# A change to a kernel

A Trainium2 kernel in Tile. Each change is traced through the code before it is run; then its result is given, and at the end why.

## The inputs

From the reference program:

~~~python
D_MODEL = 1024
BATCH = 1
SEQ = 512
DEPTH = 1
CHUNK = 64
Q_BLOCK = 128
D_A = D_MODEL // 2
N_A = 64
H_A = D_A // N_A
LORA_W = max(32, int(round(1.8 * D_A ** 0.5 / 32)) * 32)
LORA_A = max(32, int(round(1.8 * D_A ** 0.5 / 32)) * 32)
LORA_G = max(32, int(round(0.6 * D_A ** 0.8 / 32)) * 32)
LNX_EPS = 64e-5
D_B = D_MODEL // 2
HD_B = 64
H_B = D_B // HD_B
D_FF = ((8 * D_MODEL // 3 + 255) // 256) * 256
RMS_EPS = 1e-6
SHIFT_COLS = 3 * D_A + LORA_W + LORA_A + LORA_G
FOX_COLS = 3 * D_B + H_B
IN_COLS = SHIFT_COLS + FOX_COLS + 2 * D_MODEL
kernel_name = "rwkv7_fox_gated_macaron_block"
_drawn_inputs = setup_inputs
def setup_inputs(seed: int = 0) -> dict:
    key = jax.random.key(seed)
    ks = jax.random.split(key, 28)
    L = DEPTH
    f32 = jnp.float32
    def nrm(k, shape, scale):
        return jax.random.normal(k, shape, f32) * scale
    def gain(k, shape):
        return 1.0 + 0.05 * jax.random.normal(k, shape, f32)
    return {
        "x": nrm(ks[0], (BATCH, SEQ, D_MODEL), 1.0),
        "ffn1_norm": gain(ks[1], (L, D_MODEL)),
        "ffn1_w1": nrm(ks[2], (L, D_MODEL, D_FF), D_MODEL ** -0.5),
        "ffn1_w3": nrm(ks[3], (L, D_MODEL, D_FF), D_MODEL ** -0.5),
        "ffn1_w2": nrm(ks[4], (L, D_FF, D_MODEL), D_FF ** -0.5),
        "mix_norm": gain(ks[5], (L, D_MODEL)),
        "w_in": nrm(ks[6], (L, D_MODEL, IN_COLS), D_MODEL ** -0.5),
        "shift_mu": jax.random.uniform(ks[7], (L, SHIFT_COLS), f32),
        "rwkv_w0": jax.random.uniform(ks[8], (L, D_A), f32, -6.5, -1.5),
        "rwkv_w_up": nrm(ks[9], (L, LORA_W, D_A), 0.5 * LORA_W ** -0.5),
        "rwkv_a0": nrm(ks[10], (L, D_A), 0.1),
        "rwkv_a_up": nrm(ks[11], (L, LORA_A, D_A), LORA_A ** -0.5),
        "rwkv_g_up": nrm(ks[12], (L, LORA_G, D_A), LORA_G ** -0.5),
        "rwkv_k_k": 0.85 + 0.05 * jax.random.normal(ks[13], (L, D_A), f32),
        "rwkv_k_a": gain(ks[14], (L, D_A)),
        "rwkv_r_k": nrm(ks[15], (L, H_A, N_A), 0.1),
        "rwkv_lnx_g": gain(ks[16], (L, D_A)),
        "rwkv_lnx_b": nrm(ks[17], (L, D_A), 0.02),
        "rwkv_proj": nrm(ks[18], (L, D_A, D_MODEL), D_A ** -0.5),
        "fox_f_bias": 2.0 + 0.5 * jax.random.normal(ks[19], (L, H_B), f32),
        "fox_q_norm": gain(ks[20], (L, HD_B)),
        "fox_k_norm": gain(ks[21], (L, HD_B)),
        "fox_proj": nrm(ks[22], (L, D_B, D_MODEL), D_B ** -0.5),
        "w_out": nrm(ks[23], (L, D_MODEL, D_MODEL), D_MODEL ** -0.5),
        "ffn2_norm": gain(ks[24], (L, D_MODEL)),
        "ffn2_w1": nrm(ks[25], (L, D_MODEL, D_FF), D_MODEL ** -0.5),
        "ffn2_w3": nrm(ks[26], (L, D_MODEL, D_FF), D_MODEL ** -0.5),
        "ffn2_w2": nrm(ks[27], (L, D_FF, D_MODEL), D_FF ** -0.5),
        "final_norm": gain(jax.random.fold_in(key, 99), (D_MODEL,)),
    }
def setup_inputs(seed=0):
    import zlib
    import numpy as np
    out = dict(_drawn_inputs(seed))
    spreads = {}
    factors = {'rwkv_w_up': 8.0,
     'rwkv_a0': 5.371,
     'rwkv_k_k': 4.188,
     'rwkv_k_a': 3.855,
     'rwkv_lnx_g': 4.191,
     'rwkv_lnx_b': 8.0,
     'fox_q_norm': 7.86,
     'fox_k_norm': 8.0,
     'ffn2_norm': 3.047}
    for name, (base, spread) in spreads.items():
        noise = np.random.default_rng([zlib.crc32(name.encode()), seed]).standard_normal(out[name].shape)
        drawn = base * np.exp(spread * noise) if base else spread * noise
        out[name] = __import__('jax').numpy.asarray(drawn.astype(out[name].dtype))
    for name, factor in factors.items():
        out[name] = (out[name] * factor).astype(out[name].dtype)
    return out
~~~

## The kernel

This version passes the check below. Parts that the changes do not touch are left out, as marked.

~~~python
import math
from contextlib import ExitStack
import concourse.bass as bass
import concourse.tile as tile
from concourse import mybir
from concourse.masks import make_identity
from concourse._compat import with_exitstack
F32 = mybir.dt.float32
F32R = mybir.dt.float32r
BF16 = mybir.dt.bfloat16
AF = mybir.ActivationFunctionType
ALU = mybir.AluOpType
AX = mybir.AxisListType
PSUM = bass.MemoryType.PSUM
DRAM = bass.MemoryType.DRAM
P = 128
T = 512
D = 1024
KD = D // P
# ... lines 20 to 22 left out
NP = DA // P
C = 32
# ... lines 25 to 36 left out
COL_Q = COL_W + 160
COL_KF = COL_Q + 512
COL_VF = COL_KF + 512
COL_F = COL_VF + 512
COL_GA = COL_F + 8
COL_GB = COL_GA + D
@with_exitstack
def kernel_body(
# ... lines 45 to 47 left out
    rwkv_lnx_g, rwkv_lnx_b, rwkv_proj, fox_f_bias, fox_q_norm, fox_k_norm, fox_proj,
    w_out, ffn2_norm, ffn2_w1, ffn2_w3, ffn2_w2, final_norm, out,
):
    nc = tc.nc
    class Queued:
        def __init__(q, eng, on=True):
            q.eng, q.last, q.on = eng, None, on
        def __getattr__(q, name):
            do = getattr(q.eng, name)
            def call(*a, **kw):
                with tc.issue_after(q.last.ins) if q.last else ExitStack():
                    q.last = do(*a, **kw)
                return q.last
# ... lines 61 to 63 left out
    def written(on):
        for e in (dve, act, pe):
            e.on, e.last = on, None
    cp = ctx.enter_context(tc.tile_pool(name="cp", bufs=1))
    xp = ctx.enter_context(tc.tile_pool(name="xp", bufs=1))
# ... lines 69 to 71 left out
    pr = ctx.enter_context(tc.tile_pool(name="pr", bufs=3, space=PSUM))
    pf = ctx.enter_context(tc.tile_pool(name="pf", bufs=3, space=PSUM))
    dp = ctx.enter_context(tc.tile_pool(name="dp", bufs=1, space=DRAM))
    def bank(name, pool_=None):
        pool_ = pool_ or pm
        return pool_.tile([P, T], F32, tag="b", name=name)
# ... lines 78 to 86 left out
    bonesr = cp.tile([P, P], F32R, name="bonesr")
    bones = bonesr[:].bitcast(F32)
# ... lines 89 to 91 left out
    center = cp.tile([P, P], F32R, name="center")
    dve.scalar_tensor_tensor(center[:], bones, -1.0 / 64, ident[:], op0=ALU.mult, op1=ALU.add)
    epsr = cp.tile([P, 1], F32, name="epsr")
    dve.memset(epsr[:], RMS_EPS)
    epsl = cp.tile([P, 1], F32, name="epsl")
    dve.memset(epsl[:], LNX_EPS)
# ... lines 98 to 102 left out
    def load_raw(aps, kt, n):
        raw = wp.tile([P, kt, n], F32, tag="raw", name="raw", bufs=3)
        for c0, src in aps:
            loads.append(nc.sync.dma_start(raw[:, :, c0:c0 + src.shape[1]],
                                           src.rearrange("(k p) c -> p k c", p=P)))
        return raw
    def split_w(raw, kt, n, eng=None, hi_eng=None):
        hi = wp.tile([P, kt, n], F32R, tag="whi", name="whi", bufs=2)
        lo = wp.tile([P, kt, n], F32R, tag="wlo", name="wlo", bufs=2)
        (hi_eng or act).copy(hi[:], raw[:])
        (eng or dve).tensor_tensor(lo[:], raw[:], hi[:].bitcast(F32), op=ALU.subtract)
        return hi, lo
    def load_w(aps, kt, n, eng=None):
        return split_w(load_raw(aps, kt, n), kt, n, eng)
    def mm3(ps, whi, wlo, xhi, xlo, first, last, onto=False):
        pe.matmul(ps, whi, xhi, start=first, stop=False, skip_group_check=onto)
        pe.matmul(ps, whi, xlo, start=False, stop=False, skip_group_check=onto)
        return pe.matmul(ps, wlo, xhi, start=False, stop=last, skip_group_check=onto)
    def ln_act(out, in_, **kw):
# ... lines 122 to 131 stand in the diff
        cast = act.copy(dst_hi, src) if hi_eng == "act" else dve.tensor_copy(dst_hi, src)
        dve.tensor_tensor(dst_lo, src, dst_hi.bitcast(F32), op=ALU.subtract)
        return cast
    def f32(ap):
        return ap.bitcast(F32)
    edge = ctx.enter_context(tc.tile_pool(name="edge", bufs=1, side="right"))
    edge.tile([P, 48], F32, name="edge")
    xctx = ExitStack()
    rtp = xctx.enter_context(tc.tile_pool(name="xr1", bufs=1, side="right"))
    xQ = [rtp.tile([P, 4, T], F32, name=f"xT{c}") for c in range(KD // 4)]
    xT = [xQ[c // 4][:, c % 4] for c in range(KD)]
    pairs = {}
    def pair(n, c, turn=0):
        if c % 2 == 0:
            tag = f"x{n}{(c // 2 + turn) % 4}"
            pairs[n, c // 2] = xp.tile([P, 2, T], F32R, tag=tag, name=f"x{n}{c}")
        return pairs[n, c // 2][:, c % 2]
    class Norm:
        def __init__(s, gain, turn=0):
            s.hi, s.lo, s.gain, s.n, s.place = [None] * KD, [None] * KD, gain, 0, turn
            s.acc = None
            s.rstd = None
        def scale(s, c, eng=None, src=None):
            g = pc(s.gain + c)
            src = xT[c][:] if src is None else src
            hi, lo = pair("h", c, s.place), pair("l", c, s.place)
            if eng is act:
                high = act.activation(hi[:], src, AF.Copy, scale=g)
            else:
                high = dve.tensor_scalar(hi[:], src, g, None, op0=ALU.mult)
            low = dve.scalar_tensor_tensor(lo[:], src, g, hi[:].bitcast(F32),
                                           op0=ALU.mult, op1=ALU.subtract)
            s.hi[c], s.lo[c] = hi, lo
            return high, low
        def square(s, c, eng=None, src=None):
            src = xT[c][:] if src is None else src
            if s.n == 0:
                s.acc = xp.tile([P, T], F32, tag="acc", name="acc", bufs=2)
                act.activation(s.acc[:], src, AF.Square)
            else:
                sq = tmp("sq")
                act.activation(sq[:], src, AF.Square)
                if s.n < KD - 1:
                    s.tail = (eng or pool).tensor_tensor(s.acc[:], s.acc[:], sq[:], op=ALU.add)
                else:
                    s.last = sq
            s.n += 1
        def add(s, c):
            s.scale(c)
            s.square(c)
        def parts(s, a=act, v=dve):
            if s.last is not None:
                v.tensor_tensor(s.acc[:], s.acc[:], s.last[:], op=ALU.add)
            s.sum = tmp("shi", dt=F32R), tmp("slo", dt=F32R)
            a.copy(s.sum[0][:], s.acc[:])
            v.tensor_tensor(s.sum[1][:], s.acc[:], f32(s.sum[0][:]), op=ALU.subtract)
        def cols(s, ps, whi, wlo, m, holes=(), ks=range(KD), begin=True, end=True):
            mms = []
            for k in ks:
                with tc.issue_after(holes.pop(0).ins) if holes else ExitStack():
                    mms.append(mm3(ps, whi[:, k, 0:m], wlo[:, k, 0:m], s.hi[k][:], s.lo[k][:],
                                   begin and k == ks[0], end and k == ks[-1]))
            return mms
# ... lines 195 to 199 left out
    tc.keep_in_program_order(act.preload_act_table_set("natural_log_exp_and_others"))
    warm = bank("warm", pf)
    for _ in range(5):
        pe.matmul(warm[:, 0:P], ones, ones, start=True, stop=True)
    gtp = bank("gtp", pr)
# ... lines 205 to 207 left out
    with tc.tile_pool(name="x0", bufs=1) as x0:
# ... lines 209 to 212 left out
        fhi, flo = [[x0.tile([P, KD, P], F32R, name=f"fw{n}{i}") for i in range(2)] for n in ("hi", "lo")]
        first = [bank(f"f{i}") for i in range(2)]
# ... lines 215 to 225 left out
        def turn(c):
            xps[c] = bank("xtp", (pr, pf)[c % 2])
            for b in range(NB):
                qpe.transpose(xps[c][:, b * P:(b + 1) * P], xin[c][:, b, :], ident[:])
        def x_hi(c):
            nrm.hi[c] = pair("h", c)
            from_ = xps[c][:]
            if c % 2:
                qact.activation(nrm.hi[c][:], from_, AF.Copy, scale=pc(PAR_FFN1 + c))
            else:
                qdve.tensor_scalar(nrm.hi[c][:], from_, pc(PAR_FFN1 + c), None, op0=ALU.mult)
        def x_lo(c):
            nrm.lo[c] = pair("l", c)
            from_ = xps[c][:]
            qdve.scalar_tensor_tensor(nrm.lo[c][:], from_, pc(PAR_FFN1 + c), f32(nrm.hi[c][:]),
                                      op0=ALU.mult, op1=ALU.subtract)
        def x_copy(c):
            qact.copy(xT[c][:], xps[c][:])
        def w_hi(i, h):
            k = slice(*HEAD[h])
            qact.copy(fhi[i][:, k], fraw[i][:, k])
        def w_lo(i, h):
            k = slice(*HEAD[h])
            qdve.tensor_tensor(flo[i][:, k], fraw[i][:, k], f32(fhi[i][:, k]), op=ALU.subtract)
        def mul(i, c, which=(0, 1, 2)):
            for n in which:
                w_, x_ = ((fhi, nrm.hi), (fhi, nrm.lo), (flo, nrm.hi))[n]
                qpe.matmul(first[i][:], w_[i][:, c, :], x_[c][:], start=c == 0 and n == 0, stop=c == KD - 1 and n == 2)
        def square(c):
            if c == 0:
                nrm.acc = xp.tile([P, T], F32, tag="acc", name="acc", bufs=2)
                qact.activation(nrm.acc[:], xT[c][:], AF.Square)
            else:
                nrm.last = tmp("sq")
                qact.activation(nrm.last[:], xT[c][:], AF.Square)
        def add():
            qdve.tensor_tensor(nrm.acc[:], nrm.acc[:], nrm.last[:], op=ALU.add)
# ... lines 263 to 292 left out
        for c in range(2, KD):
# ... lines 294 to 303 left out
            elif c < 6:
                square(c - 2 if c == 2 else c - 3)
                if c > 2:
                    add()
            elif c == 6:
                second = [split_w(load_raw([(0, ffn1_w1[0][:, P:2 * P])], KD, P), KD, P, qdve, hi_eng=qact)]
# ... lines 310 to 314 left out
        for c in range(3, KD):
            square(c)
            add()
        nrm.last = None
        raw = load_raw([(0, ffn1_w3[0][:, P:2 * P])], KD, P)
        hi, lo = [wp.tile([P, KD, P], F32R, tag=tag, name=tag, bufs=2) for tag in ("whi", "wlo")]
        qact.copy(hi[:], raw[:])
        qdve.tensor_tensor(lo[:], raw[:], f32(hi[:]), op=ALU.subtract)
        nrm.parts(qact, qdve)
        second.append((hi, lo))
# ... lines 325 to 344 left out
        rows = xp.tile([PAR_N, P], F32, tag="rstd", name="rows")
# ... lines 346 to 367 left out
    KH, TH, LO, HI = KF // 2, T // 2, slice(0, D // 2), slice(D // 2, D)
    BLOCKS, EARLY = (KF - 2) // 4, 2
    class Seven:
# ... lines 371 to 378 left out
        def second(s, g):
            d = s.lo[g][:, :, TH:]
            dve.tensor_tensor(d, d, s.hi[g][:, :, TH:], op=ALU.subtract)
# ... lines 382 to 402 left out
        def load(s, n, g):
            r, c, more = PARTS[n]
            src = s.rows(r, g)[:, :, (LO, HI)[c]]
# ... lines 406 to 414 left out
        def out(s, ps, b, cols, by):
            o = s.O[b][:, cols]
            s.summed = dve.scalar_tensor_tensor(o, ps, by, o, op0=ALU.mult, op1=ALU.add)
# ... lines 418 to 420 left out
        def run(s):
            tc.keep_in_program_order(act.preload_act_table_set("natural_log_exp_and_others"))
            X, Y, Z, V = s.banks
            def mm(ps, n, i, k, fresh, cols=slice(0, T)):
                qh, ql = [t[:, k % 4, i * P:(i + 1) * P] for t in s.q[n % 2][k // 4]]
                wh, wl = [t[:, k % 2, cols] for t in s.slots[k // 2]]
# ... lines 427 to 491 left out
    class Wide:
# ... lines 493 to 519 left out
        def block(s, b, n, h):
            r, c, more = PARTS[n]
            k0, c0 = (4 * r + 2 * h) * P, (2 + 4 * b) * P
# ... lines 523 to 526 left out
        def add(s, to, b, n, h):
# ... lines 528 to 603 left out
        def turn(s, fs, half):
# ... lines 605 to 609 left out
            for f in fs:
                cols = slice(half * TH, (half + 1) * TH)
# ... lines 612 to 619 left out
        def finish(s, m):
# ... lines 621 to 633 left out
            def scaled(to, func):
                for i in range(2):
                    act.activation(to[i], X[i][:], func, scale=s.rc[:, i:i + 1])
# ... lines 637 to 665 left out
        def gate(s, m):
            b, n = s.order[m]
            if n == 6 and b >= EARLY:
                for t in s.p[b]:
                    act.activation(t, t, AF.Silu)
# ... lines 671 to 674 left out
        def gated(s, j):
            h, t = s.seven.hidden(j), s.sa[j]
            act.activation(t, t, AF.Silu)
            dve.tensor_tensor(h, h, t, op=ALU.mult)
        def unit(s, ps, w, ks=range(KD)):
# ... lines 680 to 688 left out
        def root(s):
# ... lines 690 to 692 left out
            nrm.rstd = xp.tile([P, T], F32, tag="rstd", name="rstd")
# ... lines 694 to 702 left out
        def blocks(s, pa, pb, more):
# ... lines 704 to 721 left out
            for m, (b, n) in enumerate(s.order):
                apart = n == 4 and (b < EARLY or b == end)
                early = m < 2 * EARLY
                ps = s.X[b % 2] if n in (0, 2, 3, 5) or early else s.X[(b + 1) % 2] if n == 6 or apart else s.Y[b % 2]
                onto = n in (2, 3, 5) or (n == 6 and early) or (n == 4 and not apart)
                last = m + 2 >= len(s.order)
                if last:
                    sv.slots += s.ring[2 * m % 4:2 * m % 4 + 2]
                for h in range(2):
                    wh, wl = s.ring[(2 * m + h) % 4]
# ... lines 732 to 776 left out
    mix = Norm(PAR_MIX, 2)
# ... lines 778 to 815 left out
        act.activation(rc, rc, AF.Ln, bias=epsr[:, 0:1], scale=1.0 / D)
        act.activation(rc, rc, AF.Exp, scale=-0.5)
# ... lines 818 to 821 left out
    def spread_root(dg, behind):
        ps = bank("rows", pr)
        with tc.issue_after(behind.ins):
            pe.matmul(ps[:], ones, dg[:], start=True, stop=True)
        mix.rstd = xp.tile([P, T], F32, tag="rstd", name="rstd")
# ... lines 827 to 836 left out
    with tc.tile_pool(name="hp", bufs=1) as hp:
# ... lines 838 to 845 left out
        pe.last, dve.last, act.last = qpe.last, qdve.last, qact.last
# ... lines 847 to 863 left out
    def win(c0, n=P):
        return [(0, W[:, c0:c0 + n])]
    nrm2 = Norm(PAR_FFN2)
    with ExitStack() as mx:
        rp = mx.enter_context(tc.tile_pool(name="rp", bufs=1))
        holes = []
# ... lines 870 to 894 left out
        mms = mix.cols(psa[0:72, :], *wa, 72, [seven1.turned] * 2, ks=(4, 5), end=False)
        tail(seven1, mms[-1])
        mms = mix.cols(psa[0:72, :], *wa, 72, [seven1.turned] * 2, ks=(6, 7), begin=False, end=False)
        mms = mix.cols(psg[0:96, :], *wg, 96, [mms[-1]] * 4, ks=range(4, KD), end=False)
        mms = mix.cols(psa[0:72, :], *wa, 72, [mms[-1]] * 4, ks=range(4), begin=False)
        mms = mix.cols(psg[0:96, :], *wg, 96, [mms[-1]] * 4, ks=range(4), begin=False)
# ... lines 901 to 919 left out
        lg = tmp("lg")
        lgsave = dp.tile([96, T], F32, name="lgsave")
        fz = la
        def normed(ps, rows=P):
            u = tmp("u")
            dve.tensor_tensor(u[0:rows, :], ps[0:rows, :], mix.rstd[0:rows, :], op=ALU.mult)
            return u
# ... lines 927 to 935 left out
        act.on, act.last = True, None
        ready[2 * DA] = load_w(win(2 * DA), KD, P)
        lw, lx = [codes[:, i] for i in range(2)]
        act.copy(lw[q0], la[q0, :])
        act.copy(lw[q2], la[q0, :])
        dve.tensor_tensor(lw[q1], la[q0, :], f32(lw[q0]), op=ALU.subtract)
        act.copy(lx[q1], la[q1, :])
        act.copy(lx[q0], la[q1, :])
        dve.tensor_tensor(lx[q2], la[q1, :], f32(lx[q1]), op=ALU.subtract)
# ... lines 945 to 948 left out
        for o, c0, mu in ((spare[2], DA, 4), (spare[3], 0, 0)):
            ps = bank("pk", pf)
            spread = mix.cols(ps[:], *ready.pop(c0), P)
            shifted(o, normed(ps), P, PAR_MU + mu)
        za = []
        for p in range(NP):
            za.append((zslots[2 * p], zslots[2 * p + 1]))
            for i, (w_, x_, par0, o) in enumerate(((uw, lw, PAR_W0, zslots[2 * p]), (ux, lx, PAR_A0, zslots[2 * p + 1]))):
                ps = bank("pz", (pr, pf)[i])
                with tc.issue_after(spread[2 * p + i].ins):
                    pe.matmul(ps[:], w_[0:96, p * P:(p + 1) * P], x_[0:96, :], start=True, stop=True)
                tc.keep_in_program_order(act.activation(o, ps[:], AF.Sigmoid, bias=pc(par0 + p)))
        logs = tc.keep_in_program_order(act.preload_act_table_set("natural_log_exp_and_others"))
        xctx.close()
        fctx = ExitStack()
        vtp = fctx.enter_context(tc.tile_pool(name="vtp", bufs=1, side="right"))
        pctx = ExitStack()
        t2 = pctx.enter_context(tc.tile_pool(name="t2", bufs=1, side="right"))
        cmask = t2.tile([P, T], F32, name="cmask")
# ... lines 968 to 972 left out
        V4 = rp.tile([P, NP, T], F32, name="V4", tag="V4")
        vs = [V4[:, p] for p in range(NP)]
# ... lines 975 to 977 left out
        def prep(name, p, n=T):
            if p % 2 == 0:
                return alt[name]
            t = t2.tile([P, n], F32, name=name, tag=name)
            return t[:]
        def work(name, dt=F32):
            late = name in ("kka", "rk", "bon")
            return t2.tile([P, T], dt, name=name, tag="sb" if late else "sa", bufs=3 if late else 5)
        def column(c0, p, o, mu):
            ps = bank("pk")
            mms = mix.cols(ps[:], *(ready.pop(c0 + p * P, None) or load_w(win(c0 + p * P), KD, P)), P)
            u = t2.tile([P, T], F32, name="u", tag="u", bufs=3)
            dve.tensor_tensor(u[:], ps[:], mix.rstd[:], op=ALU.mult)
            shifted(o, u, P, PAR_MU + mu + p)
            return mms
        gsave = dp.tile([2 * KD, P, T], F32, name="gsave")
        class Columns:
            def __init__(s, name, at):
                s.ps = bank(name)
                s.w = load_w(win(at), KD, P)
            def go(s, ks=range(KD), behind=()):
                s.mms = mix.cols(s.ps[:], *s.w, P, [behind] if behind else [], ks, ks[0] == 0, ks[-1] == KD - 1)
                return s.mms[-1]
        class Gate(Columns):
            def __init__(s, m):
                s.m = m
                super().__init__("pgt", COL_GA + m * P)
            def out(s, plain=False):
                g = xp.tile([P, T], F32, tag="acc", name="gs", bufs=2)
                if plain:
                    dve.tensor_copy(g[:], s.ps[:])
                elif s.m < NP:
                    dve.tensor_tensor(g[:], s.ps[:], mix.rstd[:], op=ALU.mult)
                else:
                    act.copy(g[:], s.ps[:])
                nc.gpsimd.dma_start(gsave[s.m], g[:])
        def plain_gate(m):
            gate = Gate(m)
            gate.go()
            gate.out()
            return gate.mms
        after = []
        def step(p):
            if p % 3 == 0:
                k, r = spare[2], spare[3]
            else:
                k, r = [t2.tile([P, T], F32, name=f"{n}{p}")[:] for n in "kr"]
            v = vs[p]
# ... lines 1026 to 1030 left out
            act.activation(kk[:], k[:], AF.Copy, scale=pc(PAR_KK + p))
            sq = work("ksq")
            act.activation(sq[:], kk[:], AF.Square)
            hi, lo = work("khi", F32R), work("klo", F32R)
            split(hi[:], lo[:], sq[:])
            t = work("kt")
            act.activation(t[:], a[:], AF.Identity, bias=nka[:, p:p + 1], scale=pc(PAR_KA + p))
            dve.scalar_tensor_tensor(k[:], t[:], 1.0, k[:], op0=ALU.add, op1=ALU.mult)
            with tc.issue_after(after[-1].ins) if after else ExitStack():
                dve.tensor_tensor_scan(cz[:], cmask[:], cz[:], initial=0.0, op0=ALU.mult, op1=ALU.add)
# ... lines 1041 to 1043 left out
            with tc.issue_after(logs.ins):
                act.activation(Pi[:], cz[:], AF.Exp, scale=DEC)
                act.activation(Pp[:, :, 1:C + 1], ch(cz), AF.Exp, scale=-DEC)
            pool.tensor_copy(PC[:, p, :], Pp[:, :, C])
            after.append(dve.tensor_tensor(BK[:, :, 1, :], ch(k), ch(Pi), op=ALU.mult))
            mms = column(0, p, r, 0) if p else spread
            ps = bank("pn", pf)
            with tc.issue_after(mms[2].ins):
                pe.matmul(ps[:], bonesr[:], hi[:], start=True, stop=False)
                pe.matmul(ps[:], bonesr[:], lo[:], start=False, stop=True)
            rn = work("krn")
            act.activation(rn[:], ps[:], AF.Relu, bias=tiny[:, 1:2])
            with tc.issue_after(logs.ins):
                act.activation(rn[:], rn[:], AF.Ln, bias=tiny[:, 0:1])
            act.activation(rn[:], rn[:], AF.Exp, scale=-0.5)
            dve.tensor_tensor(kk[:], kk[:], rn[:], op=ALU.mult)
# ... lines 1060 to 1070 left out
            mms = plain_gate(p)
            gps = [pr.tile([P, 8, 2, C], F32, tag="b", name="gp") for _ in range(2)]
            for a_ in range(2):
                with tc.issue_after(mms[5].ins):
# ... lines 1075 to 1096 left out
            ps = bank("pn", pr)
            hi, lo = work("rhi", F32R), work("rlo", F32R)
            split(hi[:], lo[:], rk[:])
            with tc.issue_after(gm.ins):
                pe.matmul(ps[:], bonesr[:], hi[:], start=True, stop=False)
                pe.matmul(ps[:], bonesr[:], lo[:], start=False, stop=True)
            bon = work("bon")
            dve.tensor_tensor(bon[:], ps[:], v[:], op=ALU.mult)
            act.activation(bon[:], bon[:], AF.Identity, bias=pc(PAR_LB + p))
# ... lines 1106 to 1109 left out
        t2 = fctx.enter_context(tc.tile_pool(name="fx", bufs=1, side="right"))
# ... lines 1111 to 1113 left out
        TT = t2.tile([P, 2 * T], F32, tag="pt", name="TT")
# ... lines 1115 to 1117 left out
        prod = t2.tile([P, C * C // 4], F32, name="prod", tag="tr", bufs=2)
        for t in range(C - 1):
            n, m = t + 1, C - 1 - t
            pv = prod[:, 0:n * m].rearrange("p (a b) -> p a b", b=m)
            dve.tensor_tensor(pv, TT[:, 0:n, t:t + 1].broadcast_to([P, n, m]),
                              Lu[:, t, n:C].unsqueeze(1).broadcast_to([P, n, m]), op=ALU.mult)
            inv = dve.tensor_tensor(TT[:, 0:n, n:C], TT[:, 0:n, n:C], pv, op=ALU.add)
        tw = nc.scalar.dma_start(Td[:], TT)
        Tb = Tall[:].rearrange("p (a c t) -> p a c t", a=2, c=NC)
        tv = Td[:].rearrange("(q i u) s t -> q i s u t", q=2, i=2)
        for i in range(2):
            for q in range(2):
                o = i * 64 + q * C
                nc.gpsimd.dma_start(
                    Tb[o:o + C].rearrange("p a c t -> p (a c) t")[:, :, q * C:(q + 1) * C], tv[q, i])
        def heads():
            return [(p, q) for p in range(NP) for q in range(2)]
        def half(q):
# ... lines 1136 to 1150 stand in the diff
                c0, s.par0 = ((COL_Q, PAR_Q), (COL_KF, PAR_K))[n]
                s.o = t2.tile([P, T], F32, name=f"qk{c0}{p}", tag=f"qk{c0}{p}")
                s.at = c0 + p * P
            def weights(s):
                super().__init__("pq", s.at)
            def load(s, holes=()):
                s.weights()
                mix.cols(s.ps[:], *s.w, P, holes)
            def out(s):
                dve.tensor_tensor(s.o[:], s.ps[:], mix.rstd[:], op=ALU.mult)
            def high(s):
                s.hi = s.part(0) if s.part else tmp("shi", dt=F32R)
                act.copy(s.hi[:], s.sq[:])
            def square(s):
                s.sq = tmp("qsq")
                act.activation(s.sq[:], s.o[:], AF.Square)
            def sum(s, behind=None):
                lo = s.part(1) if s.part else tmp("slo", dt=F32R)
                dve.tensor_tensor(lo[:], s.sq[:], f32(s.hi[:]), op=ALU.subtract)
                s.ps = bank("pq2", pf)
                with tc.issue_after(behind.ins) if behind else ExitStack():
                    for i, part in enumerate((s.hi, lo)):
                        last = pe.matmul(s.ps[:], bonesr[:], part[:], start=i == 0, stop=i == 1)
                return last
            def log(s):
                s.rn = tmp("qrn")
                act.activation(s.rn[:], s.ps[:], AF.Ln, bias=epsr[:, 0:1], scale=1.0 / 64)
            def root(s):
                qks["last"] = act.activation(s.rn[:], s.rn[:], AF.Exp, scale=-0.5)
            def scale(s):
                dve.scalar_tensor_tensor(s.o[:], s.o[:], pc(s.par0), s.rn[:], op0=ALU.mult, op1=ALU.mult)
# ... lines 1182 to 1185 left out
        def load_qk(p, holes=()):
            rows = [Rows(p, n) for n in range(2)]
            for r in rows:
                r.load(holes)
# ... lines 1190 to 1192 left out
            for r in rows:
                each([r], "log", "root", "scale")
            qks[p] = [r.o for r in rows]
        qks = {}
        vw = [load_w([(0, W[k0 * P:(k0 + 2) * P, COL_VF:COL_VF + 512])], 2, 512, dve) for k0 in range(0, KD, 2)]
        vt = []
        vps = [bank(f"pv{b}", q_) for b, q_ in zip(range(NB), (pm, pm, pf, pf))]
        for kg, (wh, wl) in enumerate(vw):
            for b in range(NB):
                bs = slice(b * P, (b + 1) * P)
                for k in range(2):
                    kk = kg * 2 + k
                    mm3(vps[b][:], mix.hi[kk][:, bs], mix.lo[kk][:, bs], wh[:, k, :], wl[:, k, :],
                        kk == 0, kk == KD - 1)
        for b in range(NB):
            o = vtp.tile([P, T], F32, name=f"vt{b}", tag=f"vt{b}")
            act.activation(o[:], vps[b][:], AF.Copy, scale=rc[:, b:b + 1])
            vt.append(o)
# ... lines 1211 to 1213 left out
        nf = t2.tile([P, T], F32, name="nf", tag="tr", bufs=2)
        act.activation(nf[FR, :], fz[FR, :], AF.Abs)
        act.activation(nf[FR, :], nf[FR, :], AF.Exp, scale=-1.0)
        act.activation(nf[FR, :], nf[FR, :], AF.Ln, bias=onec[FR, 0:1])
        klc = [t2.tile([P, T], F32R, name=f"klc{q}", tag=f"klc{q}") for q in range(2)]
# ... lines 1219 to 1222 left out
        for r in (a0, b0):
            r.load()
            act.copy(r.o[:], r.ps[:])
        a1.load()
        b1.weights()
        at = b1.go(range(2))
        written(True)
        dve.last, pe.last = inv, at
        for r in (a0, b0):
            dve.tensor_tensor(r.o[:], r.o[:], mix.rstd[:], op=ALU.mult)
        dve.scalar_tensor_tensor(nf[FR, :], fz[FR, :], 0.0, nf[FR, :], op0=ALU.min, op1=ALU.subtract)
# ... lines 1234 to 1236 left out
        dve.tensor_tensor_scan(fz[FR, :], ones[FR, 0:1].broadcast_to([8, T]), nf[FR, :], initial=0.0, op0=ALU.mult, op1=ALU.subtract)
# ... lines 1238 to 1250 left out
        a0.scale()
        each((b0,), "log", "root", "scale")
# ... lines 1253 to 1255 left out
        a1.scale()
        b1.high()
        rooted = act.last
        at = ahead.go(range(7))
        gate_out, ahead = ahead.out, ahead.go(range(7, KD), b1.sum(at))
        for q in range(2):
            o = (1 - q) * 64
            dve.tensor_tensor(klc[q][o + 32:o + 40, :], fz[FR, :], f32(klc[0][FR, :]), op=ALU.subtract)
        each((b1,), "log", "root")
        gate_out(True)
        last = dve.last
        written(False)
        with tc.issue_after(last.ins):
            b1.scale()
        for p in range(2):
            qks[p] = [r.o for r in rows[2 * p:2 * p + 2]]
# ... lines 1272 to 1280 left out
        def stage(c, behind=None):
            late = ExitStack()
            if behind:
                late.enter_context(tc.issue_after(behind.ins))
            vp = pr.tile([P, NP, 2, 64], F32, tag="b", name="vp")
            for p in range(NP):
                pe.transpose(vp[0:64, p].rearrange("p a b -> p (a b)"), vs[p][:, c * C:(c + 2) * C], ident[:])
            bp = pr.tile([P, NP, 2, 64], F32, tag="b", name="bp")
# ... lines 1289 to 1292 left out
            for j in range(2):
                Rj, Dj = Rs[(c + j) % 4], Ds[(c + j) % 4]
                for q in range(2):
                    o = 32 + (1 - q) * 64
                    act.copy(Rj[o:o + 32, :, q, :], vp[j * C:(j + 1) * C, :, q, :])
                    act.copy(Dj[half(1 - q), :, q, :], bp[half(j), :, q, :])
        stage(0)
        read = []
        for c in range(NC):
            R, Rn, Dt = Rs[c % 4], Rs[(c + 1) % 4], Ds[c % 4]
            cs = slice(c * C, (c + 1) * C)
            xps = pr.tile([P, 2, 64], F32, tag="b", name="xps")
            for p, q in heads()[::-1]:
                o = (p // 2) * 64 + q * C
                with tc.issue_after(ahead.ins):
# ... lines 1308 to 1310 left out
            read.append(dve.tensor_copy(Xs[:], xps[:]))
            ups = pr.tile([P, 2, 64], F32, tag="b", name="ups")
            for p in range(NP):
                h = half(p // 2)
                hu = pe.matmul(ups[h, p % 2, :], Tb[h, p % 2, c, :], Xs[h, p % 2, :], start=True, stop=True)
            for i in range(2):
                act.copy(R[64:96, 2 * i:2 * i + 2, 0, :], ups[64 * i:64 * i + 32])
                act.copy(R[0:32, 2 * i:2 * i + 2, 1, :], ups[64 * i + 32:64 * i + 64])
            if c + 1 < NC:
                sps = pr.tile([P, NP, 64], F32, tag="b", name="sps")
                for p, q in heads()[::-1]:
                    hs = pe.matmul(sps[half(q), p, :], Dt[:, p, q, :], R[:, p, q, :], start=True, stop=True)
            yps = pr.tile([P, NP, C], F32, tag="b", name="yps")
            for p, q in heads()[::-1]:
                with tc.issue_after(hs.ins):
                    hy = pe.matmul(yps[half(q), p, :], R[:, p, q, :], G[p][q][:, c, 1, :], start=True, stop=True)
            if c + 1 < NC:
                for q in range(2):
                    dve.tensor_tensor(Rn[half(q), :, q, :], sps[half(q)],
                                      PC[half(q), :, c:c + 1].broadcast_to([64, NP, 64]), op=ALU.mult)
# ... lines 1331 to 1337 stand in the diff
        qb = [rp.tile([P, T], F32R, name="qb0", tag="la"), t2.tile([P, T], F32R, name="qb1", tag="qb1")]
        for p in range(NP):
            qp, kp = qks[p]
            qa = [t2.tile([P, T], F32R, tag=f"qa{q}", name=f"qa{q}") for q in range(2)]
            kb = [t2.tile([P, T], F32R, tag=f"kb{q}", name=f"kb{q}") for q in range(2)]
            for q in range(2):
                h_, g_ = half(q), half(1 - q)
                h = 2 * p + q
                with tc.issue_after(rooted.ins):
                    act.copy(qa[q][h_, :], qp[h_, :])
                    act.copy(qb[q][h_, :], qp[h_, :])
                behind = ExitStack()
                if q:
                    behind.enter_context(tc.issue_after(read[AHEAD[p]].ins))
                    if p:
                        behind.enter_context(tc.issue_after(copied[-2].ins))
                dve.tensor_copy(kb[q][h_, :], kp[h_, :])
                dve.tensor_copy(kb[q][g_, :], kp[h_, :])
                dve.tensor_copy(qb[q][g_, :], sel[g_, h:h + 1].broadcast_to([64, T]))
                if not q:
                    behind.enter_context(tc.issue_after(read[AHEAD[p]].ins))
                dve.tensor_tensor(klc[q][h_, :], kp[h_, :], f32(kb[q][h_, :]), op=ALU.subtract)
                dve.tensor_tensor(qa[q][g_, :], qp[h_, :], f32(qa[q][h_, :]), op=ALU.subtract)
                behind.close()
            mx_ = [tp.tile([P, 2 * NB], F32, tag=f"mx{q}", name=f"mx{q}", bufs=2) for q in range(2)]
            for i, bl in enumerate(((0, 1), (2,), (3,))):
                at = {b: sum(c + 1 for c in bl[:j]) * P for j, b in enumerate(bl)}
                w = sum(b + 1 for b in bl) * P
                lps, trs = [], []
                for q in range(2):
                    lp = pf.tile([P, T], F32, tag="b", name="lp")
                    lps.append(lp)
# ... lines 1370 to 1375 left out
                for q in range(2):
                    pt, mx = pts[:, q], mx_[q]
                    for b in bl:
# ... lines 1379 to 1381 left out
                        act.activation(pt[:, at[b]:at[b] + n], l, AF.Exp, bias=mb, accum_out=mx[:, NB + b:NB + b + 1])
# ... lines 1383 to 1386 left out
                        dve.tensor_scalar(v, v, mx[:, NB + b:NB + b + 1], None, op0=ALU.mult)
                for q in range(2):
                    tpp = lps[q]
                    for k in range(w // P):
                        pe.transpose(tpp[:, k * P:(k + 1) * P], pts[:, q, k * P:(k + 1) * P], ident[:])
                    tr = t2.tile([P, T], F32, tag="tr", name="tr", bufs=2)
                    act.copy(tr[:, 0:w], tpp[:, 0:w])
                    trs.append(tr)
                av = lps[1]
                for j, b in enumerate(bl):
                    for k in range(b + 1):
                        o = at[b] + k * P
                        for q in range(2):
                            h = 2 * p + q
                            pe.matmul(av[half(q), j * P:(j + 1) * P], vt[k][:, h * 64:(h + 1) * 64],
                                      trs[q][:, o:o + P], start=k == 0, stop=k == b)
                copied.append(dve.tensor_copy(qp[:, bl[0] * P:(bl[-1] + 1) * P], av[:, 0:len(bl) * P]))
# ... lines 1404 to 1464 stand in the diff
            nc.gpsimd.dma_start(slot[m], gsave[m])
            if NP <= m < NP + 3:
                with tc.issue_after(read[-1].ins):
                    dve.tensor_tensor(slot[m], slot[m], mix.rstd[:], op=ALU.mult)
        def late_tanh(m, behind):
            if m < NP + 3:
                with tc.issue_after(behind.ins):
                    act.activation(slot[m], slot[m], AF.Tanh, scale=0.5)
        for m in range(3):
            late_tanh(m, parted)
        rtp = ctx.enter_context(tc.tile_pool(name="xr2", bufs=1, side="right"))
        xS = [rtp.tile([P, 4, T], F32, name=f"xS{c}") for c in range(KD // 4)]
        xT[:] = [xS[c // 4][:, c % 4] for c in range(KD)]
        for c in range(KD):
            nc.gpsimd.dma_start(xT[c][:], xsave[c])
        ms = []
        ml = [sp.tile([P, NP, T], F32R, name="ml0", tag="Tall"), rp.tile([P, NP, T], F32R, name="ml1", tag="V4")]
        ml = [t[:, p] for t in ml for p in range(NP)]
        mh = [h[:, i] for h in [duo(f"G{p}{q}", f"mh{p}{q}", F32R) for p in (2, 3) for q in range(2)] for i in range(2)]
        for m in range(KD):
            g = slot[m]
            ps = proj(m, rwkv_proj, ya)
            dve.scalar_tensor_tensor(g, g, 1.0, ps[:], op0=ALU.add, op1=ALU.mult)
            dve.tensor_tensor(g, g, gslot[m], op=ALU.add)
            ms.append((mh[m], ml[m]))
            late_tanh(m + 3, split(*ms[m], g))
        for m in range(KD):
            wh, wl = load_w([(0, w_out[0][:, m * P:(m + 1) * P])], KD, P)
            ps = bank("pw")
            with tc.issue_after(done.ins) if m else ExitStack():
                for k in range(KD):
                    done = mm3(ps[:], wh[:, k, :], wl[:, k, :], ms[k][0], ms[k][1], k == 0, k == KD - 1)
            dve.scalar_tensor_tensor(xT[m][:], ps[:], 0.5, xT[m][:], op0=ALU.mult, op1=ALU.add)
            nrm2.add(m)
        sctx.close()
    class Last(Seven):
        PARTED = (slice(0, TH), slice(TH, T))
        def part(s, b, cols):
            s.power(b, cols, s.wide.small[0])
            nr = s.wide.small[2]
            dve.tensor_scalar(nr[:, b:b + 1], s.wide.small[0][:, b:b + 1], 1.0 / D, RMS_EPS, op0=ALU.mult, op1=ALU.add)
            o = s.O[b][:, cols]
            dve.tensor_tensor(o, o, s.fg[:, cols], op=ALU.mult)
        def whole(s, b, cols, other):
            rest, nr, r = s.wide.small[1:4]
            s.power(b, cols, rest)
            r, o, o2 = r[:, b:b + 1], s.O[b][:, cols], s.O[b][:, other]
            act.activation(r, rest[:, b:b + 1], AF.Ln, bias=nr[:, b:b + 1], scale=1.0 / D)
            act.activation(r, r, AF.Exp, scale=-0.5)
            act.activation(o2, o2, AF.Copy, scale=r)
            bs = slice(b * P, (b + 1) * P)
            nc.scalar.dma_start(out[0, bs, other], o2)
            def scaled():
                dve.scalar_tensor_tensor(o, o, r, s.fg[:, cols], op0=ALU.mult, op1=ALU.mult)
                nc.sync.dma_start(out[0, bs, cols], o)
            return scaled
# ... lines 1521 to 1529 left out
        def finished(s, i, cols):
            if i == 0:
                s.scaled = s.whole(i, LO, HI)
                return
            b, (rest, nr, r) = slice(i, i + 1), s.wide.small[1:4]
            if cols == s.parts[1]:
                rest = s.wide.small[0]
                with tc.issue_after(s.summed.ins):
                    s.scaled()
            s.power(i, cols, rest)
            if cols == s.parts[0]:
                dve.tensor_scalar(nr[:, b], rest[:, b], 1.0 / D, nr[:, b], op0=ALU.mult, op1=ALU.add)
                return
            act.activation(r[:, b], rest[:, b], AF.Ln, bias=nr[:, b], scale=1.0 / D)
            act.activation(r[:, b], r[:, b], AF.Exp, scale=-0.5)
            for j, queue in enumerate((nc.sync, nc.scalar)):
# ... lines 1546 to 1548 left out
                act.activation(o2, o2, AF.Copy, scale=r[:, b])
# ... lines 1550 to 1552 left out
    with tc.tile_pool(name="hp", bufs=1) as hp:
        hp.tile([P, 96], F32, name="lead")
        wide = Wide(hp, Last, nrm2, ffn2_w1[0], ffn2_w3[0], ffn2_w2[0], xS, osave)
        def tokens(m):
            ps = bank("ot", pf)
# ... lines 1558 to 1560 left out
            act.copy(o, ps[:])
# ... lines 1562 to 1565 left out
        ps = [bank("pa"), bank("pb", pr)]
        wide.ssum = bank("ssum", pr)
        written(True)
        ws = [split_w(raws[0], KD, P)]
        nrm2.parts()
        ws.append(split_w(raws[1], KD, P))
        act.preload_act_table_set("natural_log_exp_and_others")
        wide.unit(ps[0], ws[0])
        ws.append(split_w(raws[2], KD, P))
# ... lines 1575 to 1585 left out
        pa, pb = bank("pa", pr), bank("pb", pf)
        ws.append(split_w(raws[3], KD, P))
# ... lines 1588 to 1596 left out
_INS = ['x', 'ffn1_norm', 'ffn1_w1', 'ffn1_w3', 'ffn1_w2', 'mix_norm', 'w_in', 'shift_mu',
        'rwkv_w0', 'rwkv_w_up', 'rwkv_a0', 'rwkv_a_up', 'rwkv_g_up', 'rwkv_k_k', 'rwkv_k_a', 'rwkv_r_k',
        'rwkv_lnx_g', 'rwkv_lnx_b', 'rwkv_proj', 'fox_f_bias', 'fox_q_norm', 'fox_k_norm', 'fox_proj',
        'w_out', 'ffn2_norm', 'ffn2_w1', 'ffn2_w3', 'ffn2_w2', 'final_norm']
def kernel(**inputs):
# ... lines 1602 to 1606 left out
    for name in _INS:
        a = np.ascontiguousarray(inputs[name])
        arrays[f"in_{name}_dram"] = a
        args.append(nc.dram_tensor(f"in_{name}_dram", a.shape, mybir.dt.from_np(a.dtype), kind="ExternalInput").ap())
# ... lines 1611 to 1615 left out
~~~

## The check

Each version is built for the chip and then run in the instruction-level simulator with its race detector on. The run must end, and the outputs must be finite and agree with the reference within bounds. A version can fail by a data race, a semaphore race, a deadlock, NaN or inf, wrong values, a read of memory that it has not written, or a refusal by the build. The simulator fills memory that was never written with NaN and refuses most reads of bytes that still belong to an earlier tile. Tile gives a tile its slot at its first write; tiles of one tag take their slots in the order in which the code first writes them, while other ready work may be reordered; a deadlock over slots is found when the kernel is built.

## Change 1, to the kernel above

~~~diff
--- before.py
+++ after.py
@@ -122,10 +122,13 @@
         pre = act.preload_act_table_set("natural_log_exp_and_others")
         tc.keep_in_program_order(pre)
         tc.keep_in_program_order(act.activation(out, in_, AF.Ln, **kw))
-    def exact(ps, mat, src):
+    def parts_of(src):
         hi, lo = tmp("shi", dt=F32R), tmp("slo", dt=F32R)
         act.copy(hi[:], src)
         dve.tensor_tensor(lo[:], src, hi[:].bitcast(F32), op=ALU.subtract)
+        return hi, lo
+    def exact(ps, mat, src, parts=None):
+        hi, lo = parts or parts_of(src)
         pe.matmul(ps, mat[:], hi[:], start=True, stop=False)
         pe.matmul(ps, mat[:], lo[:], start=False, stop=True)
     def split(dst_hi, dst_lo, src, hi_eng="act"):
@@ -1136,15 +1139,20 @@
             return slice(q * 64, (q + 1) * 64)
         def gate(c0, m, g):
             ps = bank("pgt")
-            mix.cols(ps[:], *load_w(win(c0 + m * P), KD, P), P, holes)
-            dve.tensor_tensor(g, ps[:], mix.rstd[:], op=ALU.mult)
-            with tc.issue_after(qks["last"].ins):
-                qks["tanh"] = act.activation(g, g, AF.Tanh, scale=0.5)
+            mms = mix.cols(ps[:], *load_w(win(c0 + m * P), KD, P), P, holes)
+            def out():
+                dve.tensor_tensor(g, ps[:], mix.rstd[:], op=ALU.mult)
+                with tc.issue_after(qks["last"].ins):
+                    act.activation(g, g, AF.Tanh, scale=0.5)
+            return mms[-1], out
         def early(n):
             m = n + NP + 3
             g = xp.tile([P, T], F32, tag="acc", name="gs", bufs=2)
-            gate(COL_GA, m, g[:])
-            nc.sync.dma_start(gsave[m], g[:])
+            mm, scaled = gate(COL_GA, m, g[:])
+            def out():
+                scaled()
+                nc.sync.dma_start(gsave[m], g[:])
+            return mm, out
         class Rows(Columns):
             def __init__(s, p, n):
                 s.part = (lambda i: t2.tile([P, T], F32R, name=f"{'hl'[i]}{n}", tag=f"{('qa', 'kb')[n]}{i}")) if p < 2 else None
@@ -1331,7 +1339,7 @@
             holes += [hx, hx, hu, hu, hy, hy] + [hy] * (c >= NC // 2)
             if c % 2 == 0 and c + 2 < NC:
                 stage(c + 2, hy)
-            act.copy(V4[:, :, cs], yps[:])
+            filled = act.copy(V4[:, :, cs], yps[:])
         AHEAD = (1, 6, 9, 12)
         yb, copied = [], []
         pts = t2.tile([P, 2, T], F32, tag="pt", name="pts")
@@ -1404,61 +1412,105 @@
                 if p == 0 and i < 2:
                     load_qk(i + 2, holes)
                 elif 3 * p + i < 3 * NP - 1:
-                    early(3 * p - 2 + i)
+                    gate_mm, gate_out = early(3 * p - 2 + i)
+                    if 3 * p + i < 3 * NP - 2:
+                        gate_out()
             yb.append(qp)
-        def proj(m, wt, y):
-            wh, wl = load_w([(0, wt[0][:, m * P:(m + 1) * P])], NP, P)
+        def part_y(p, home):
+            l = t2.tile([P, T], F32R, name=f"yl{p}", tag=f"qk{COL_KF}{p}")
+            split(home[:], l[:], yb[p][:])
+            return home[:], l[:]
+        ybs = [part_y(p, t2.tile([P, T], F32R, name=f"yh{p}", tag=("qa0", "qa1", "kb0")[p])) for p in range(NP - 1)]
+        def proj_w(m, wt):
+            return load_w([(0, wt[0][:, m * P:(m + 1) * P])], NP, P)
+        def proj(m, wt, y, w=None):
+            wh, wl = w or proj_w(m, wt)
             ps = bank("ppj")
             for k in range(NP):
                 mm3(ps[:], wh[:, k, :], wl[:, k, :], y[k][0], y[k][1], k == 0, k == NP - 1)
             return ps
         def halves(tiles):
             return [t[:, i * 8:(i + 1) * 8].rearrange("p c a t -> p (c a t)") for t in tiles for i in range(2)]
-        with tc.issue_after(qks["tanh"].ins):
-            logs = act.preload_act_table_set("natural_log_exp_and_others")
         gslot = halves([g for gg in G for g in gg])
         tslot = [Tall[:, i * T:(i + 1) * T] for i in range(4)]
         ya = [duo(f"BK{p}", f"ya{p}", F32R) for p in range(NP)]
         ya = [[t[:, i] for i in range(2)] for t in ya]
-        gup = gslot[10]
+        gup, lg, bons = gslot[10], gslot[11], gslot[12:16]
         nc.sync.dma_start(gup[0:96, :], rwkv_g_up[0])
-        lg = gslot[11]
         nc.sync.dma_start(lg[0:96, :], lgsave[:])
-        bons = gslot[12:16]
         for p in range(NP):
             nc.sync.dma_start(bons[p], bsave[p])
-        for p in range(NP):
-            y = vs[p]
-            yc = bank("yc", pr)
-            if p < 2:
-                pe.matmul(yc[:], f32(center[:]), y, start=True, stop=True)
+        for m in range(KD):
+            nc.gpsimd.dma_start(gslot[m], gsave[KD + m])
+        ybs.append(part_y(NP - 1, vtp.tile([P, T], F32R, name="yh3", tag="vt3")))
+        fws = [proj_w(0, fox_proj)]
+        ycs, sqs, pgs, pus, parts = [None] * NP, [None] * NP, [None] * NP, [None] * NP, {}
+        gl = [t2.tile([P, T], F32R, name=f"gl{i}", tag=tag) for i, tag in enumerate(("kb1", "klc0", "klc1", "qb1"))]
+        def first(p):
+            ycs[p] = bank("yc", pr)
+            if p < NP - 1:
+                pe.matmul(ycs[p][:], f32(center[:]), vs[p], start=True, stop=True)
             else:
-                exact(yc[:], center, y)
-            sq = gslot[8 + p % 2]
-            act.activation(sq, yc[:], AF.Square)
-            ps = bank("pg", pf)
-            exact(ps[:], bonesr, sq)
+                exact(ycs[p][:], center, None, parts["y"])
+        def squared(p):
+            sqs[p] = gslot[8 + p % 2]
+            act.activation(sqs[p], ycs[p][:], AF.Square)
+        def second(p):
+            pgs[p] = bank("pg", pf)
+            exact(pgs[p][:], bonesr, None, parts[p])
+            pus[p] = bank("pg", pf)
+            mm = [(gl[0], gl[2]), (gl[0], gl[3]), (gl[1], gl[2])]
+            for i, (g_, l_) in enumerate(mm):
+                pe.matmul(pus[p][:], g_[0:96, p * P:(p + 1) * P], l_[0:96, :], start=i == 0, stop=i == 2)
+        def logs(p):
             rn = tslot[p]
-            with tc.issue_after(logs.ins):
-                act.activation(rn, ps[:], AF.Ln, bias=epsl[:, 0:1], scale=1.0 / 64)
-                act.activation(rn, rn, AF.Exp, scale=-0.5)
-            dve.tensor_tensor(y, yc[:], rn, op=ALU.mult)
+            act.activation(rn, pgs[p][:], AF.Ln, bias=epsl[:, 0:1], scale=1.0 / 64)
+            act.activation(rn, rn, AF.Exp, scale=-0.5)
+        def normed(p):
+            rn, y = tslot[p], vs[p]
+            dve.tensor_tensor(y, ycs[p][:], rn, op=ALU.mult)
             dve.scalar_tensor_tensor(y, y, pc(PAR_LG + p), bons[p], op0=ALU.mult, op1=ALU.add)
-            ps = bank("pg", pf)
-            pe.matmul(ps[:], gup[0:96, p * P:(p + 1) * P], lg[0:96, :], start=True, stop=True)
-            dve.tensor_tensor(y, y, ps[:], op=ALU.mult)
-            parted = split(*ya[p], y)
-        ybs = []
-        for p in range(NP):
-            o = vtp.tile([P, T], F32R, name=f"yh{p}", tag=f"vt{p}")
-            l = t2.tile([P, T], F32R, name=f"yl{p}", tag=f"qk{COL_KF}{p}")
-            split(o[:], l[:], yb[p][:])
-            ybs.append((o[:], l[:]))
+            dve.tensor_tensor(y, y, pus[p][:], op=ALU.mult)
+            return split(*ya[p], y)
+        def gated(m, ps):
+            dve.scalar_tensor_tensor(gslot[m], gslot[m], 1.0, ps[:], op0=ALU.add, op1=ALU.mult)
+        def weights():
+            fws.append(proj_w(len(fws), fox_proj))
+        written(True)
+        pe.last, act.last, dve.last = gate_mm, filled, copied[-1]
+        weights()
+        gate_out()
+        for p in range(3):
+            first(p)
+        squared(0)
+        parts[0] = parts_of(sqs[0])
+        squared(1)
+        parts[1] = parts_of(sqs[1])
+        ps = proj(0, fox_proj, ybs, fws[0])
+        act.preload_act_table_set("natural_log_exp_and_others")
+        for i, src in enumerate((gup, lg)):
+            act.copy(gl[2 * i][0:96, :], src[0:96, :])
+            dve.tensor_tensor(gl[2 * i + 1][0:96, :], src[0:96, :], f32(gl[2 * i][0:96, :]), op=ALU.subtract)
         for m in range(KD):
-            g = gslot[m]
-            nc.gpsimd.dma_start(g, gsave[KD + m])
-            ps = proj(m, fox_proj, ybs)
-            dve.scalar_tensor_tensor(g, g, 1.0, ps[:], op0=ALU.add, op1=ALU.mult)
+            if m < NP:
+                second(m)
+            if m + 2 < KD:
+                weights()
+            gated(m, ps)
+            if m < NP:
+                logs(m)
+                if m == 0:
+                    parts["y"] = parts_of(vs[3])
+                    squared(2)
+                if m and m + 1 < NP:
+                    parts[m + 1] = parts_of(sqs[m + 1])
+                parted = normed(m)
+            if m + 1 < KD:
+                ps = proj(m + 1, fox_proj, ybs, fws[m + 1])
+            if m == 1:
+                first(3)
+                squared(3)
+        written(False)
         fctx.close()
         slot = [h[:, i] for h in [duo(f"RD{p}", f"ga{p}") for p in range(NP)] for i in range(2)]
         for m in range(KD):
~~~

### Trace

1. The hunks, in order.
 - Hunk 1 splits `exact` into `parts_of(src)` (tiles `shi`, `slo`) and the two matmuls, with a new `parts` argument.
 - Hunk 2 makes `gate` and `early` return the last matmul and a closure. The closure does the multiply, the tanh and the store into `gsave[m]`. `qks["tanh"]` goes away.
 - Hunk 3 names the last `act.copy` into `V4` as `filled`.
 - Hunk 4a holds back the last `gate_out()`.
 - Hunk 4b adds `part_y` (tags `qa0`, `qa1`, `kb0`, `vt3`, `qk{COL_KF}{p}`) and `proj_w`.
 - Hunk 4c moves the loads `gslot[m] <- gsave[KD + m]` up.
 - Hunk 4d orders the tail under `written(True)`, with `gl` in tags `kb1`, `klc0`, `klc1`, `qb1`. Its banks are `yc` in `pr`, `pg` in `pf` and `ppj` in the default pool.

2. Hunk 1. Does every caller still get a valid pair? `hi, lo = parts or parts_of(src)` takes a nonempty tuple as given. `exact(ycs[p][:], center, None, parts["y"])` never reaches `parts_of(None)`, provided `parts["y"]` is set. It is set at m == 0, and `first(3)` runs at m == 1. Closed.

3. Split pairs. The buffer count of `shi`/`slo` is in a left-out line. With slots for two pairs, the first writes come in the order parts[0], parts[1], "y", parts[2], parts[3].
 - "y" needs parts[0] free, and `second(0)` is written before it.
 - parts[2] (m = 1) needs parts[1] free, and `second(1)` is written before it.
 - parts[3] (m = 2) needs "y" free, and `first(3)` is at the end of m = 1.
 With slots for two pairs there is no cycle.

4. Hunk 2 and the held gate. The loop calls `early(3 * p - 2 + i)` when `3 * p + i < 3 * NP - 1`, which is below 11 with NP = 4.
 - First trip: p = 0, i = 2 gives `early(0)`, m = 0 + 4 + 3 = 7. Here 3p + i = 2 < 10, so `gate_out()` runs at once.
 - Middle trip: p = 2, i = 0 gives `early(4)`, m = 11, also at once.
 - Last trip: p = 3, i = 1 gives `early(8)`, m = 15. Here 3p + i = 10 and `10 < 10` is false, so `gate_out()` is not called.
 p = 3, i = 2 gives 11 and makes no gate. The multiply, the tanh and `nc.sync.dma_start(gsave[m], g[:])` for m = 15 are therefore traced later, after `written(True)` and `weights()`.

5. Who reads `gsave[15]`? The moved loop is
 `for m in range(KD): nc.gpsimd.dma_start(gslot[m], gsave[KD + m])`.
 With KD = 8, m = 0 reads `gsave[8]`, m = 3 reads `gsave[11]`, and m = 7 reads `gsave[15]`. The loop stands before `ybs.append(part_y(NP - 1, ...))`, before `fws = [proj_w(0, fox_proj)]`, and before the later `gate_out()`. The load of slice 15 is traced ahead of the only printed store to that slice.

6. Could another line have filled `gsave[15]` earlier? `gsave` is created once by `dp.tile([2 * KD, P, T], ...)`. `plain_gate(p)` in `step` fills 0 to 3. The `early` calls fill 7 to 14 at once and 15 late. The `Gate` objects in the left-out lines have to account for 4, 5 and 6, since the later loop reads `gsave[m]` from 0 to 7. Nothing printed writes 15 a second time, and before the change slice 15 came solely from `early(8)`.

7. Could the dependency tracking turn the pair round? Dependencies follow the traced access history. With the read first and the write second, the pair is a write-after-read: the sync store waits for the gpsimd load. No edge makes the load wait for the store. `issue_after` edges on the compute engines do not touch this load either. The load is on the gpsimd queue, the store on sync, and the Trainium skill says two DMAs are ordered for a kernel only by a completion semaphore wait. Here that wait runs the wrong way. The load takes unwritten DRAM on every schedule.

8. Where do the bytes go? `gslot[7]` is read by `gated(7, ps)` as `(g + 1) * ps`, then by `dve.tensor_tensor(g, g, gslot[m], op=ALU.add)` for m = 7. They would reach `ms[7]` and every `w_out` product. Slices 8 to 14 are stored before the loop in trace order, so those seven loads get a true read-after-write wait.

9. Weights, `whi`/`wlo` with two slots. fws[0] and fws[1] are written before the loop. At m = 0, fws[2] needs fws[0] released; `proj(0)` precedes it. At m = 3, fws[5] needs fws[3] free, and `proj(3)` closed m = 2. At m = 5, fws[7] is made, and `m + 2 < KD` stops there. The count is 8, matching `fws[m + 1]` up to 7. Closed.

10. PSUM. `pr` has three slots: ycs[0], ycs[1], ycs[2]. ycs[3] at the end of m = 1 needs ycs[0] released, whose last reader is `normed(0)` at m = 0. `pf` has three slots: pgs[0], pus[0], pgs[1], then pus[1] needs pgs[0], read last by the Ln in `logs(0)`, before `second(1)`. At m = 2, pgs[2] needs pus[0] free, read in `normed(0)`, and pus[2] needs pgs[1] free, read in `logs(1)`. Both precede. In the default pool each `ppj` is read by `gated` one trip later. No cycle appears.

11. Squares. `squared(2)` overwrites `gslot[8]` at m = 0, after parts[0] was taken from it. `squared(3)` overwrites `gslot[9]` at m = 1, after parts[1] was. parts[2] and parts[3] are taken at m = 1 and m = 2, each after its square. `gslot[0..7]` are disjoint from these.

12. `gl` and homes. Only rows 0:96 of each `gl` tile are written, and matmuls read `[0:96]` only. The three matmuls are hi·hi, hi·lo, lo·hi: `(gl[0], gl[2])`, `(gl[0], gl[3])`, `(gl[1], gl[2])`, with gl[0]/gl[1] from `gup` and gl[2]/gl[3] from `lg`. The names match. Tags `qa0`, `qa1`, `kb0`, `kb1`, `klc*`, `qb1` were last used by the p = 3 attention work, written earlier; `vt3` was last read by the `av` matmuls, also earlier. Closed.

13. Hunk 3: `filled` is the result of the last copy, at c = NC - 1, and the queue starts from existing instructions (`gate_mm`, `filled`, `copied[-1]`). Closed.

14. Weighing. The one fault found is certain on every schedule. The load of `gsave[15]` into `gslot[7]` precedes its only store, so it reads DRAM that nothing has written. It would show as NaN further on, but the first event is the unwritten read. It is an ordered read-then-write, so it is not a race. The forecast is a read of never-written memory.

Verdict before the run: it reads memory that it has not written, or goes out of bounds (chance of passing: 4 in 100).

### Result

The version produced NaN or inf.

~~~text
NonfiniteError: gsave_2817 has 65536 nan elements, 100%
~~~

## Trying a fix

Step 5 found this fault. `gsave_2817` is the `gsave` tile; 65536 is P × T = 128 × 512, one slice, entirely NaN: `gsave[15]`. A repair must trace that load after the held `gate_out()`; moving only this load keeps the gate late and the others early.

~~~diff
--- before.py
+++ after.py
@@ -1441,5 +1441,5 @@
         for p in range(NP):
             nc.sync.dma_start(bons[p], bsave[p])
-        for m in range(KD):
+        for m in range(KD - 1):
             nc.gpsimd.dma_start(gslot[m], gsave[KD + m])
         ybs.append(part_y(NP - 1, vtp.tile([P, T], F32R, name="yh3", tag="vt3")))
@@ -1481,4 +1481,5 @@
         weights()
         gate_out()
+        nc.gpsimd.dma_start(gslot[KD - 1], gsave[2 * KD - 1])
         for p in range(3):
             first(p)
~~~

The load of slice 15 now follows its store in the trace, so Tile makes it wait for the written data. `gslot[7]` is first needed by `gated(7, ps)`, much later, and no square or bonus uses it. No tile or bank is added, and the load stays last of the eight. The remaining risk is a second fault in the reordered tail, such as a slot cycle that rests on left-out buffer counts. Chance of passing: 88 in 100.

The patched version passed the check.

The run confirms that moving the load of slice 15 behind its store is enough for the check; the patched version was not run on a chip. The patch cures the fault: the load of slice 15 becomes a read traced after its store, so it waits for it. It gives up the early issue of one load, while the other seven keep their new place. No other place needed mending for the check to pass, and no run tested a hunk alone.

## Why change 1 failed

The deciding rule comes from the kernel's code and from Tile's access tracking: a read traced before its write gets the old bytes, and the write is made to wait for the read. Before the change, `early(8)` stored slice 15 within the attention loop, and its load stood in the later `fox_proj` loop, so trace order protected the pair.

A chip would be harmed too: `gslot[7]` would take whatever that DRAM held and carry it into `ms[7]` and the `w_out` products (not run). The DMA page of the Trainium skill says that the order a kernel author has between dependent DMAs is a wait on the first one's completion, and in the failing version none runs from store to load.

The trace in hindsight. The cause was reached, but the kind of report was not. Steps 4 and 5 decided it, and step 7 gave the direction of the dependency.

Step 14 is false in its forecast of the report: "It would show as NaN further on, but the first event is the unwritten read" treats these as two reports. The check reported the NaN in `gsave` itself, so the NaN was the first thing met.

The result supports step 6's claim that nothing earlier filled slice 15; its account of slices 4, 5 and 6 rested on left-out lines.

To carry over. When a change defers a write to a tile, or moves a read of that tile earlier, list each slice's write and read in traced order, the first and last loop trips included. A NaN-filled DRAM slice read early may be reported as NaN in that tensor.
